# A change to a kernel

A Trainium2 kernel in Tile. Each change is traced through the code before it is run; then its result is given, and at the end why.

## The inputs

From the reference program:

~~~python
D_MODEL = 1024
BATCH = 1
SEQ = 1024
DEPTH = 1
GRID_W = 64
CTX_LEN = 256
MLSTM_HEADS = 4
MLSTM_DH = 128
MLSTM_W = MLSTM_HEADS * MLSTM_DH
MLSTM_CHUNK = 64
QK_CONV = 3
N_GATES = 4 * MLSTM_HEADS
ATTN_HEADS = 8
KV_HEADS = 2
ATTN_DH = 64
ATTN_W = ATTN_HEADS * ATTN_DH
KV_W = KV_HEADS * ATTN_DH
GQA_GROUP = ATTN_HEADS // KV_HEADS
WINDOW = 128
ATTN_BLOCK = 128
ROPE_BASE = 10000.0
ROPE_AXIS_PAIRS = ATTN_DH // 4
MIX_W = MLSTM_W + ATTN_W
IN_SPLITS = (2 * MLSTM_W, 3 * MLSTM_W, 4 * MLSTM_W, 4 * MLSTM_W + N_GATES,
             4 * MLSTM_W + N_GATES + ATTN_W, 4 * MLSTM_W + N_GATES + ATTN_W + KV_W)
IN_COLS = 4 * MLSTM_W + N_GATES + ATTN_W + 2 * KV_W
D_FF = 2816
FFN_CONV = 3
EPS = 1e-6
kernel_name = 'hymba_mlstm_swa_convglu_dit'
_drawn_inputs = setup_inputs
def setup_inputs(seed: int = 0) -> dict:
    key = jax.random.key(seed)
    ks = jax.random.split(key, 20)
    nrm = lambda k, shape, s: jax.random.normal(k, shape, jnp.float32) * s
    f_bias = jnp.linspace(3.0, 6.0, MLSTM_HEADS, dtype=jnp.float32)
    zero_h = jnp.zeros((MLSTM_HEADS,), jnp.float32)
    gate_base = jnp.stack([zero_h, f_bias, zero_h, f_bias]).reshape(-1)
    return {
        'x': nrm(ks[0], (BATCH, SEQ, D_MODEL), 1.0),
        'c': nrm(ks[1], (BATCH, D_MODEL), 1.0),
        'ctx': nrm(ks[2], (BATCH, CTX_LEN, D_MODEL), 1.0),
        'c_ctx': nrm(ks[3], (D_MODEL,), 1.0),
        'w_ada': nrm(ks[4], (DEPTH, D_MODEL, 6 * D_MODEL), 0.5 * D_MODEL ** -0.5),
        'b_ada': nrm(ks[5], (DEPTH, 6 * D_MODEL), 0.02),
        'norm_mix': 1.0 + nrm(ks[6], (DEPTH, D_MODEL), 0.02),
        'norm_ffn': 1.0 + nrm(ks[7], (DEPTH, D_MODEL), 0.02),
        'w_in': nrm(ks[8], (DEPTH, D_MODEL, IN_COLS), D_MODEL ** -0.5),
        'gate_b': gate_base[None, :] + nrm(ks[9], (DEPTH, N_GATES), 0.1),
        'qk_conv_w': nrm(ks[10], (DEPTH, QK_CONV, 2 * MLSTM_W), QK_CONV ** -0.5),
        'qk_conv_b': nrm(ks[11], (DEPTH, 2 * MLSTM_W), 0.02),
        'mlstm_norm': 1.0 + nrm(ks[12], (DEPTH, MLSTM_W), 0.02),
        'attn_sink': nrm(ks[13], (DEPTH, ATTN_HEADS), 0.5),
        'w_out': nrm(ks[14], (DEPTH, MIX_W, D_MODEL), MIX_W ** -0.5),
        'w_up': nrm(ks[15], (DEPTH, D_MODEL, 2 * D_FF), D_MODEL ** -0.5),
        'ffn_conv_w': nrm(ks[16], (DEPTH, FFN_CONV, D_FF), FFN_CONV ** -0.5),
        'ffn_conv_b': nrm(ks[17], (DEPTH, D_FF), 0.02),
        'w_down': nrm(ks[18], (DEPTH, D_FF, D_MODEL), D_FF ** -0.5),
        'final_norm': 1.0 + nrm(ks[19], (D_MODEL,), 0.02),
    }
def setup_inputs(seed=0):
    import zlib
    import numpy as np
    out = dict(_drawn_inputs(seed))
    spreads = {}
    factors = {'ctx': 3.172,
     'norm_mix': 8.0,
     'norm_ffn': 8.0,
     'qk_conv_b': 173.944,
     'mlstm_norm': 32.398,
     'attn_sink': 8.0,
     'ffn_conv_b': 23.414,
     'final_norm': 22.655}
    for name, (base, spread) in spreads.items():
        noise = np.random.default_rng([zlib.crc32(name.encode()), seed]).standard_normal(out[name].shape)
        drawn = base * np.exp(spread * noise) if base else spread * noise
        out[name] = jnp.asarray(drawn.astype(out[name].dtype))
    for name, factor in factors.items():
        out[name] = (out[name] * factor).astype(out[name].dtype)
    return out
~~~

## The kernel

This version passes the check below. Parts that the changes do not touch are left out, as marked.

~~~python
from contextlib import ExitStack
import numpy as np
import concourse.bass as bass
import concourse.tile as tile
from concourse import mybir
F32 = mybir.dt.float32
F32R = mybir.dt.float32r
BF16 = mybir.dt.bfloat16
AF = mybir.ActivationFunctionType
ALU = mybir.AluOpType
AX = mybir.AxisListType
PSUM = bass.MemoryType.PSUM
DRAM = bass.MemoryType.DRAM
P = 128
D = 1024
KT = D // P
SEQ = 1024
CTX = 256
NL = SEQ // P
NC = CTX // P
NCH = NL + NC
H = 4
DH = 128
AH = 8
KVH = 2
ADH = 64
FF = 2816
NF = FF // P
EPS = 1e-6
BIG = 1e30
XW = 272
PB = 6
RATE = 1.4
RATE3 = 0.37
QB = 2
GC = (-1, 1, 3, 5)
NA = 1
LAG = 2
LW3 = 12
FN = 7
TN = 5
SA = 2
LW = 5
WBS = (4, 4, 5, 6)
HB = 2
CUT = 4
MV = ((1, 3), (3,), (1, 3))
SP = {}
# ... lines 49 to 53 left out
NSP = _o
RW = {}
# ... lines 56 to 59 left out
NRW = _o
def build(tc, I, out, dbg=None):
    nc = tc.nc
    dbg = dbg or {}
    V, S, G, T = nc.vector, nc.scalar, nc.gpsimd, nc.tensor
    top = ExitStack()
    cp = top.enter_context(tc.tile_pool(name="cp", bufs=1))
    ident = cp.tile([P, P], F32, name="ident")
    identr = cp.tile([P, P], F32R, name="identr")
    identb = cp.tile([P, P], BF16, name="identb")
    ones = cp.tile([P, P], F32, name="ones")
    amask = cp.tile([P, 2, P], BF16, name="amask")
    nsink = cp.tile([P, AH], F32, name="nsink")
    sp = cp.tile([P, NSP], F32, name="sp")
    ada2 = cp.tile([P, 32], F32, name="ada2")
    scc = cp.tile([P, KT], F32, name="scc")
    eps_t = cp.tile([P, 1], F32, name="eps_t")
    cp.tile([P, 24], F32, name="pad")
    def spc(n, i=0, w=1):
        a = SP[n][0] + i
        return sp[:, a:a + w]
    def rwc(n, i=0, w=None):
        a, b = RW[n]
        return rw[:, a + i:(b if w is None else a + i + w)]
    nc.sync.dma_start(sp[:], I["sp"])
    nc.sync.dma_start(ident[:], I["cst"][:, 0])
    def dump(name, ap):
        if name in dbg:
            nc.sync.dma_start(dbg[name], ap)
    kvp = top.enter_context(tc.tile_pool(name="kvp", bufs=1, space=DRAM))
    kv_d = kvp.tile([NCH, P, 2 * P], F32, name="kv_d")
    q_d = kvp.tile([NL, P, AH, P], F32, name="q_d")
    row_d = kvp.tile([32, P], F32, name="row_d")
    x2_d = [kvp.tile([P, D], F32, name=f"x2_d{b}") for b in range(NL)]
    act_d = [kvp.tile([P, SEQ], F32, name=f"act_d{m}") for m in range(NF)]
    rstk = ExitStack()
    rp = rstk.enter_context(tc.tile_pool(name="rp", bufs=1, side="right"))
    ym = rp.tile([P, NL, 512], F32, name="ym")
    p1 = ExitStack()
    hps = [p1.enter_context(tc.tile_pool(name=f"hp{n}", bufs=1)) for n in range(2)]
    hl = [[hps[n].tile([P, KT, 512], F32R, name=f"hl{n}{i}") for i in range(2)] for n in range(2)]
    cstk = ExitStack()
    sr = cstk.enter_context(tc.tile_pool(name="sr", bufs=2, side="right"))
    hcp = cstk.enter_context(tc.tile_pool(name="hcp", bufs=1, side="right"))
    hc = [hcp.tile([P, KT, CTX], F32R, name=f"hc{i}") for i in range(2)]
    def hsl(part, kt, c):
        if c < NC:
            return hc[part][:, kt, c * P:(c + 1) * P]
        c -= NC
        return hl[c // 4][part][:, kt, c % 4 * P:(c % 4 + 1) * P]
    st = p1.enter_context(tc.tile_pool(name="st", bufs=2))
    def load_split(src, w, rawf=None):
        hi, lo = (st.tile([P, KT, XW], F32R, name=n, tag=n)[:].rearrange("p a b -> p (a b)")[:, :KT * w]
                  .rearrange("p (k f) -> p k f", k=KT) for n in ("wh", "wl"))
        for q in range(2):
            ks = slice(4 * q, 4 * q + 4)
            raw = rawf() if rawf else sr.tile([P, 4, XW], F32, name="wr", tag="wr")
            nc.sync.dma_start(raw[:, :, :w], src[:, ks, :])
            S.copy(hi[:, ks, :w], raw[:, :, :w])
            V.tensor_tensor(out=lo[:, ks, :w], in0=raw[:, :, :w], in1=hi[:, ks, :w].bitcast(F32), op=ALU.subtract)
        return hi, lo
    pdk, pkk, plk, pa_ = (ExitStack() for _ in range(4))
    pd = pdk.enter_context(tc.tile_pool(name="pd", bufs=2, space=PSUM, side="right"))
    pk = pkk.enter_context(tc.tile_pool(name="pk", bufs=1, space=PSUM))
    pl = plk.enter_context(tc.tile_pool(name="pl", bufs=4, space=PSUM))
    xp = p1.enter_context(tc.tile_pool(name="xp", bufs=2))
    gates = xp.tile([P, NCH, 16], F32, name="gates", bufs=1)
    tri = xp.tile([P, 2, P], F32, name="tri", bufs=1)
    bigr = xp.tile([P, 2, P], F32R, name="bigr", bufs=1)
    rw = xp.tile([P, 536], F32, name="rw", bufs=1)
    rope = xp.tile([P, 2, NL, ADH], F32, name="rope", bufs=1)
    p0 = ExitStack()
    xt = p0.enter_context(tc.tile_pool(name="xt", bufs=1))
    xin = p0.enter_context(tc.tile_pool(name="xin", bufs=3))
    xT = xt.tile([P, KT, NCH * P], F32, name="xT")
    ssum = xt.tile([P, NCH], F32, name="ssum")
    rstd = xt.tile([P, NCH], F32, name="rstd")
    sc = xt.tile([P, 2 * KT], F32, name="sc")
    arow = xt.tile([2, 2048], F32, name="arow")
    modG = xt.tile([P, KT, 2], F32, name="modG")
    modS = xt.tile([P, KT, 2], F32, name="modS")
    V.memset(eps_t[:], EPS)
    V.memset(ones[:], 1.0)
    V.tensor_scalar(out=spc("qkc", 0, 32), in0=spc("qkc", 0, 32), scalar1=0.5, scalar2=None, op0=ALU.mult)
    S.activation(sc[:], spc("c", 0, 2 * KT), AF.Silu)
    V.tensor_copy(scc[:], sc[:].rearrange("p (k j) -> p k j", j=2)[:, :, 0])
    def x_tile(c):
        xi = xin.tile([P, D], F32, name="xi", tag="xi")
        src = I["ctx"][c * P:(c + 1) * P, :] if c < NC else I["x"][(c - NC) * P:(c - NC + 1) * P, :]
        nc.sync.dma_start(xi[:], src)
        jk = xin.tile([P, D], BF16, name="jk", tag="jk", bufs=1)
# ... lines 151 to 153 left out
        V.tensor_scalar(out=xi[:], in0=xi[:], scalar1=rstd[:, c:c + 1], scalar2=None, op0=ALU.mult)
        for q in range(2):
            pt = pl.tile([P, 4, P], F32, name="pt", tag="l")
# ... lines 157 to 160 left out
    def bc(ap, n):
        return ap.unsqueeze(2).broadcast_to([ap.shape[0], ap.shape[1], n])
    pas = {}
    def ada_piece(n, q, cut=1):
        if q == 0:
            pas[n] = pd.tile([P, 512], F32, name="pa", tag="d")
        pa = pas[n][:2]
        wt = st.tile([P, KT, XW], F32R, name="wt", tag=("wh", "wl")[q])
# ... lines 169 to 179 left out
    def scalars(half):
        pmt = pl.tile([P, 512], F32, name="pm", tag="l")
        pm = pmt[:, 0:16].rearrange("p (i j c) -> p i j c", i=2, j=4)
        for i in range(2):
            for j in range(4):
                o_ = 1024 * i + 512 * half + j * P
                T.transpose(pm[:, i, j, :], arow[:, o_:o_ + P], ident[:2, :2])
        k4 = slice(4 * half, 4 * half + 4)
        V.tensor_tensor(out=modS[:, k4], in0=pm[:, 0], in1=bc(spc("bsh_a", 4 * half, 4), 2), op=ALU.add)
        V.tensor_tensor(out=modG[:, k4], in0=pm[:, 1], in1=bc(spc("bsc_a", 4 * half, 4), 2), op=ALU.add)
        V.scalar_tensor_tensor(out=modG[:, k4], in0=modG[:, k4], scalar=1.0, in1=bc(spc("nmix", 4 * half, 4), 2),
                               op0=ALU.add, op1=ALU.mult)
    def modulate(half, grp):
        t0, w, j, dst = ((0, 256, 1, hc), (256, 512, 0, hl[0]), (768, 512, 0, hl[1]))[grp]
        for kt in range(4 * half, 4 * half + 4):
            hh = xin.tile([P, 512], F32, name="hh", tag="hh", bufs=HB)
            eng = V if kt % 4 in MV[grp] else G
            eng.tensor_scalar(out=hh[:, :w], in0=xT[:, kt, t0:t0 + w], scalar1=modG[:, kt, j:j + 1],
                              scalar2=modS[:, kt, j:j + 1], op0=ALU.mult, op1=ALU.add)
            S.copy(dst[0][:, kt, 0:w], hh[:, :w])
            V.tensor_tensor(out=dst[1][:, kt, 0:w], in0=hh[:, :w],
                            in1=dst[0][:, kt, 0:w].bitcast(F32), op=ALU.subtract)
# ... lines 202 to 219 left out
    bigf = xin.tile([P, D], F32, name="bigf", tag="xi")[:].rearrange("p (a b c) -> p a b c", a=4, b=2)
# ... lines 221 to 224 left out
    V.tensor_scalar(out=rwc("gain"), in0=rwc("gain"), scalar1=0.5, scalar2=None, op0=ALU.mult)
# ... lines 226 to 229 left out
    V.tensor_scalar(out=nsink[:], in0=rwc("sink"), scalar1=-1.0, scalar2=None, op0=ALU.mult)
    p0.close()
    mstk = ExitStack()
    gp = mstk.enter_context(tc.tile_pool(name="gp", bufs=1))
    qk = mstk.enter_context(tc.tile_pool(name="qk", bufs=2))
    tp = mstk.enter_context(tc.tile_pool(name="tp", bufs=2))
    astk = ExitStack()
    ap2 = astk.enter_context(tc.tile_pool(name="ap2", bufs=2))
    def mm3(ps, st_hi, st_lo, mv_hi, mv_lo, first, last):
        T.matmul(ps, st_hi, mv_hi, start=first, stop=False)
        T.matmul(ps, st_hi, mv_lo, start=False, stop=False)
        T.matmul(ps, st_lo, mv_hi, start=False, stop=last)
    for c in range(NCH):
        px = pd.tile([P, 512], F32, name="px", tag="d")
        for kt in range(KT):
            mm3(px[:, :XW], hsl(0, kt, c), hsl(1, kt, c), wX[0][:, kt, :], wX[1][:, kt, :], kt == 0, kt == KT - 1)
        V.tensor_tensor(out=gates[:, c, :], in0=px[:, 0:16], in1=rwc("gate_b"), op=ALU.add)
        kv = xp.tile([P, 2 * P], F32, name="kv", tag="kv", bufs=3)
        if c < NC:
            S.copy(kv[:], px[:, 16:XW])
        else:
            S.copy(kv[:, P:], px[:, 16 + P:XW])
            kr = xp.tile([P, P], F32, name="kr", tag="kr")
            S.copy(kr[:], px[:, 16:16 + P])
            ta = xp.tile([P, 2, P], F32, name="ta", tag="ta", bufs=1)
# ... lines 255 to 263 left out
    def g80(name, dt=F32):
        return gp.tile([P, 2, NCH, H], dt, name=name)
# ... lines 266 to 269 left out
    rr = gp.tile([40, 2, P], F32, name="rr")
    cm = gp.tile([40, 2, P], F32, name="cm")
    dg = gp.tile([40, 2, 40], F32, name="dg")
# ... lines 273 to 275 left out
    M_ = lf
# ... lines 277 to 279 left out
    def gate_chain():
# ... lines 281 to 283 left out
        V.scalar_tensor_tensor(out=fl(e_), in0=fl(z), scalar=-1.0, in1=fl(z), op0=ALU.mult, op1=ALU.min)
        S.activation(fl(e_), fl(e_), AF.Exp)
        V.tensor_scalar(out=fl(u_), in0=fl(e_), scalar1=2.0, scalar2=None, op0=ALU.add)
        V.reciprocal(fl(u_), fl(u_))
        V.tensor_tensor(out=fl(e_), in0=fl(e_), in1=fl(u_), op=ALU.mult)
        V.tensor_tensor(out=fl(u_), in0=fl(e_), in1=fl(e_), op=ALU.mult)
        V.tensor_scalar(out=fl(pz), in0=fl(u_), scalar1=1.0 / 15, scalar2=None, op0=ALU.mult)
        for k in (13, 11, 9, 7, 5, 3):
            V.scalar_tensor_tensor(out=fl(pz), in0=fl(pz), scalar=1.0 / k, in1=fl(u_), op0=ALU.add, op1=ALU.mult)
        V.scalar_tensor_tensor(out=fl(pz), in0=fl(pz), scalar=1.0, in1=fl(e_), op0=ALU.add, op1=ALU.mult)
        V.tensor_scalar(out=fl(z), in0=fl(z), scalar1=0.0, scalar2=None, op0=ALU.min)
        V.scalar_tensor_tensor(out=fl(lf), in0=fl(pz), scalar=-2.0, in1=fl(z), op0=ALU.mult, op1=ALU.add)
        yield
        pg = pl.tile([P, 512], F32, name="pg", tag="l")
# ... lines 298 to 302 left out
        V.tensor_tensor(out=fl(a_), in0=fl(li), in1=fl(cum), op=ALU.subtract)
        yield
        pr = pl.tile([P, 512], F32, name="pr", tag="l")
# ... lines 306 to 310 left out
        V.tensor_scalar(out=dg[:, 0], in0=ident[:40, :40], scalar1=cm[:, 0, P - 1:P], scalar2=None, op0=ALU.mult)
        V.tensor_scalar(out=dg[:, 1], in0=ident[:40, :40], scalar1=cm[:, 1, 0:1], scalar2=None, op0=ALU.mult)
        yield
        pc = pl.tile([P, 512], F32, name="pc", tag="l")
# ... lines 315 to 325 left out
        V.tensor_tensor(out=fl(M_), in0=fl(m0), in1=fl(cmx), op=ALU.max)
        V.tensor_copy(fl(mh), fl(M_))
        V.tensor_tensor(out=fl(ml), in0=fl(M_), in1=fl(mh).bitcast(F32), op=ALU.subtract)
        V.tensor_tensor(out=fl(gi), in0=fl(m0), in1=fl(M_), op=ALU.subtract)
        S.activation(fl(gi), fl(gi), AF.Exp)
        V.scalar_tensor_tensor(out=fl(gfl), in0=fl(cum), scalar=-1.0, in1=fl(M_), op0=ALU.mult, op1=ALU.subtract)
        V.tensor_scalar(out=fl(gfl), in0=fl(gfl), scalar1=88.0, scalar2=None, op0=ALU.min)
        S.activation(fl(gfl), fl(gfl), AF.Exp)
        V.tensor_tensor(out=fl(gw), in0=fl(a_), in1=fl(me), op=ALU.subtract)
        S.activation(fl(gw), fl(gw), AF.Exp)
        V.tensor_scalar(out=fl(gw), in0=fl(gw), scalar1=float(DH) ** -0.5, scalar2=None, op0=ALU.mult)
        V.tensor_tensor(out=fl(gd), in0=fl(m0), in1=fl(me), op=ALU.subtract)
        S.activation(fl(gd), fl(gd), AF.Exp)
        yield
    def conv(dst, ps, w, cb):
        S.activation(dst, ps[:, :w], AF.Identity, bias=spc("qkc", cb + 3), scale=spc("qkc", cb + 1))
        V.scalar_tensor_tensor(out=dst[:, 1:w], in0=ps[:, 0:w - 1], scalar=spc("qkc", cb), in1=dst[:, 1:w],
                               op0=ALU.mult, op1=ALU.add)
        V.scalar_tensor_tensor(out=dst[:, 0:w - 1], in0=ps[:, 1:w], scalar=spc("qkc", cb + 2), in1=dst[:, 0:w - 1],
                               op0=ALU.mult, op1=ALU.add)
    def silu(dst, ps, w):
        S.activation(ps[:, :w], dst, AF.Tanh)
        V.scalar_tensor_tensor(out=dst, in0=ps[:, :w], scalar=1.0, in1=dst, op0=ALU.add, op1=ALU.mult)
    marks = []
    def heads():
        return (qk.tile([P, NCH * P], F32, name="kT", tag="kT"), qk.tile([P, SEQ], F32, name="qT", tag="qT"),
                qk.tile([P, NCH, DH + 1], F32, name="va", tag="va"))
    def dense(h, wkq, wvo, kT, qT, va):
        def kq(which):
            pp = pk.tile([P, SEQ], F32, name="pp", tag="pp")
            pc_ = pd.tile([P, 512], F32, name="pc_", tag="d") if which == 0 else None
# ... lines 357 to 378 left out
        def vo(b):
            pv = pd.tile([P, 512], F32, name="pv", tag="d")
            for kt in range(KT):
                mm3(pv[:, :256], hsl(0, kt, NC + b), hsl(1, kt, NC + b), wvo[0][0][:, kt, :256], wvo[0][1][:, kt, :256],
                    kt == 0, kt == KT - 1)
                if kt % 2:
                    yield 0.64
            S.copy(va[:, NC + b, 0:DH], pv[:, 0:DH])
            marks.append(V.tensor_copy(ym[:, b, h * DH:(h + 1) * DH], pv[:, DH:2 * DH]).ins)
            while later:
                silu(*later.pop())
# ... lines 390 to 393 left out
        pc_ = pd.tile([P, 512], F32, name="pc_", tag="d")
# ... lines 395 to 399 left out
        vct = xp.tile([P, CTX], F32, name="vct", tag="kv", bufs=3)
# ... lines 401 to 404 left out
        pt = pl.tile([P, 512], F32, name="pt", tag="l")
# ... lines 406 to 417 left out
    def mlstm(h, kT, qT, va):
        cbk = tp.tile([P, NL, DH + 1], F32, name="cbk", tag="cbk", bufs=1)
        kwf = tp.tile([P, NCH - 1, DH], F32, name="kwf", tag="kwf", bufs=1)
        hid = tp.tile([P, NL, DH], F32, name="hid", tag="hid", bufs=1)
        hss = tp.tile([P, NL], F32, name="hss", tag="hss")
# ... lines 423 to 426 left out
        def tr(c):
            pn = pl.tile([P, 512], F32, name="pn", tag="l")
            T.transpose(pn[:, 0:P], kT[:, c * P:(c + 1) * P], ident[:])
            kwb = None
            if c != NC:
                kwb = tp.tile([P, DH], F32, name="kwb", tag="kwb", bufs=3)
                kins[0] = S.activation(kwb[:], pn[:, 0:P], AF.Copy, scale=g1(gw, 1, c)).ins
            if c < NCH - 1:
                V.tensor_scalar(out=kwf[:, c], in0=pn[:, 0:P], scalar1=g1(gw, 0, c), scalar2=None, op0=ALU.mult)
            return pn, kwb
# ... lines 437 to 441 left out
        for i, c in enumerate(order[1][:-1]):
# ... lines 443 to 448 left out
            if c == 1:
                nx = tp.tile([P, E1], F32, name="cst", tag="cst")[:]
# ... lines 451 to 471 left out
        def step(c, ps):
            T.matmul(ps, kwf[:, c], va[:, c], start=True, stop=True)
            nx = tp.tile([P, E1], F32, name="cst", tag="cst")
            if cf[0] is None:
                V.tensor_copy(nx[:], ps)
            else:
                V.scalar_tensor_tensor(out=nx[:], in0=cf[0], scalar=g1(gd, 0, c), in1=ps, op0=ALU.mult, op1=ALU.add)
            cf[0] = nx[:]
        def first(c):
            b = c - NC
            dm = tp.tile([P, 4, P], F32R, name="dm", tag="dm")
# ... lines 483 to 485 left out
            pe = pl.tile([P, 512], F32, name="pe", tag="l")
# ... lines 487 to 491 left out
            ee = tp.tile([P, 2, P], F32, name="ee", tag="ee")
# ... lines 493 to 497 left out
        def second(c, ee):
            b = c - NC
            qs = qT[:, b * P:(b + 1) * P]
            pj = pl.tile([P, 512], F32, name="pj", tag="l")
            pi = pl.tile([P, 512], F32, name="pi", tag="l")
# ... lines 503 to 508 left out
            nm = tp.tile([P, 2, E1], F32, name="nm", tag="nm")
# ... lines 510 to 512 left out
            dn = tp.tile([P, 2], F32, name="dn", tag="dn")
# ... lines 514 to 520 left out
        for c in range(NC):
            pn = pl.tile([P, 512], F32, name="pn", tag="l")
# ... lines 523 to 532 left out
        def finish():
            S.activation(hss[:], hss[:], AF.Sqrt, bias=eps_t[:], scale=1.0 / DH)
            V.reciprocal(hss[:], hss[:])
            for b in range(NL):
                V.scalar_tensor_tensor(out=yv[:, b], in0=hid[:, b], scalar=hss[:, b:b + 1], in1=yv[:, b],
                                       op0=ALU.mult, op1=ALU.mult)
# ... lines 539 to 542 left out
    onesr = gp.tile([P, P], F32R, name="onesr")
    V.tensor_copy(onesr[:], ones[:])
    def ada_second(n):
        acc = ap2.tile([P, 512], F32, name="acc", tag="acc")
        for kt in range(KT):
            w2 = ap2.tile([P, 512], F32, name="w2", tag="w2")
# ... lines 549 to 555 left out
        pq = pl.tile([P, 512], F32, name="pq", tag="l")
        for j in range(4):
            T.matmul(pq[:, j:j + 1], acc[:, j * P:(j + 1) * P], ones[:, 0:1], start=True, stop=True)
        V.tensor_tensor(out=ada2[:, 4 * n:4 * n + 4], in0=pq[:, 0:4], in1=spc("b2", 4 * n, 4), op=ALU.add)
        yield
    def ada_next():
        if ada_todo:
            g = ada_second(ada_todo.pop(0))
            next(g)
            if ada_prev:
                next(ada_prev.pop())
            ada_prev.append(g)
        elif ada_prev:
            next(ada_prev.pop())
    def row(i):
        return row_d[8 * i:8 * i + 8, :].rearrange("(o a) b -> o (a b)", o=1).broadcast_to([P, D])
    def kprep(c):
        kb = xp.tile([P, KVH, 2, ADH], F32, name="kb", tag="kv", bufs=3)
        for i in range(2):
            nc.sync.dma_start(kb[:, :, i], kv_d[c][:, 0:P].rearrange("p (g e) -> p g e", g=KVH))
        yield
        pt = pO.tile([P, 512], F32, name="po", tag="o") if c % 2 else pU.tile([P, 2 * P], F32, name="u", tag="u")
        for g in range(KVH):
            T.transpose(pt[:, g * P:(g + 1) * P], kb[:, g].rearrange("p a e -> p (a e)"), ident[:])
        pv = pt[:, 0:256].rearrange("p (g s) -> p g s", g=KVH)
        hi, lo = (kT2[i][:, :, c * P:(c + 1) * P] for i in range(2))
        S.copy(hi, pv)
        V.tensor_tensor(out=lo, in0=pv, in1=hi.bitcast(F32), op=ALU.subtract)
    def qproj(i, b):
        px = pd.tile([P, 512], F32, name="px", tag="d")
# ... lines 586 to 590 left out
        if i == 0:
            zs.append(pq.tile([P, 2, 2 * P], F32, name="z", tag="p_", bufs=PB, padded_shape=[P, 2, 320]))
        qt = zs[b][:, i]
        S.activation(qt, px[:, :256], AF.Copy, scale=float(ADH) ** -0.5)
        ta = xp.tile([P, 2 * P], F32, name="ta3", tag="ta", bufs=1)
        q4 = qt.rearrange("p (h e) -> p h e", h=4)
        rp_ = lambda j: rope[:, j, b].unsqueeze(1).broadcast_to([P, 4, ADH])
        G.tensor_tensor(out=ta[:].rearrange("p (h e) -> p h e", h=4), in0=q4, in1=rp_(1), op=ALU.mult)
        V.tensor_tensor(out=q4, in0=q4, in1=rp_(0), op=ALU.mult)
        tv = ta[:].rearrange("p (a s j) -> p a s j", s=2, j=16)
        qv = qt.rearrange("p (a s j) -> p a s j", s=2, j=16)
        G.tensor_tensor(out=qv[:, :, 0], in0=qv[:, :, 0], in1=tv[:, :, 1], op=ALU.subtract)
        G.tensor_tensor(out=qv[:, :, 1], in0=qv[:, :, 1], in1=tv[:, :, 0], op=ALU.add)
    def qtrans(i, b):
        qs = pq.tile([P, 4, 2, ADH], F32R, name="qs", tag="qs", bufs=3)
        qh = zs[b][:, i].rearrange("p (h e) -> p h e", h=4)
        S.copy(qs[:, :, 0], qh)
        V.tensor_tensor(out=qs[:, :, 1], in0=qh, in1=qs[:, :, 0].bitcast(F32), op=ALU.subtract)
        yield
        pt = pl.tile([P, 512], F32, name="pt", tag="l")
        for j in range(4):
            T.transpose(pt[:, j * P:(j + 1) * P].bitcast(F32R), qs[:, j].rearrange("p a e -> p (a e)"), identr[:])
        QT = pq.tile([P, 4, P], F32R, name="QTo", tag="QTo", bufs=2)
        S.copy(QT[:], pt[:].rearrange("p (j q) -> p j q", j=4))
        nc.sync.dma_start(q_d[b][:, 4 * i:4 * i + 4, :], QT[:].bitcast(F32))
    def load_wo(kt, eng, pool, tag=None):
        raw = wm.tile([P, D], F32, name="wor", tag="wor", bufs=2)
        nc.sync.dma_start(raw[:], I["w_out"][kt * P:(kt + 1) * P, :])
        eng.tensor_tensor(out=raw[:], in0=raw[:], in1=rga[:], op=ALU.mult)
        hi, lo = (w4(F32R, "wo4") if tag else pool.tile([P, D], F32R, name=f"wo{n}{kt}") for n in "hl")
        S.copy(hi[:], raw[:])
        V.tensor_tensor(out=lo[:], in0=raw[:], in1=hi[:].bitcast(F32), op=ALU.subtract)
        return hi, lo
    def load_vv(k):
        raw = wm.tile([P, D], F32, name="wor", tag="wor", bufs=2)
        rv = raw[:, 0:5 * P].rearrange("p (c e) -> p c e", c=5)
        nc.sync.dma_start(rv, kv_d[5 * k:5 * k + 5, :, P:].rearrange("c p e -> p c e"))
        rv = rv.rearrange("p c (g e) -> p c g e", g=KVH)
        vh, vl = (vv[:, 5 * k:5 * k + 5, :, j * ADH:(j + 1) * ADH] for j in range(2))
        S.copy(vh, rv)
        V.tensor_tensor(out=vl, in0=rv, in1=vh.bitcast(F32), op=ALU.subtract)
    QTs = {}
    def load_q(b):
        QTs[b] = wm.tile([P, AH, P], F32R, name="QT", tag="QT", bufs=2)
        return nc.sync.dma_start(QTs[b][:].bitcast(F32), q_d[b]).ins
    zs, wos, kgens, loads = [], [], [], []
    qpend = []
    def push(g):
        next(g)
        qpend.append(g)
        if len(qpend) > LAG:
            next(qpend.pop(0), 0)
    qseq = [(i, b) for h_ in range(2) for i in range(2) for b in range(4 * h_, 4 * h_ + 4)]
    def qgen():
        for t, (i, b) in enumerate(qseq):
            yield from qproj(i, b)
            if t:
                push(qtrans(*qseq[t - 1]))
            for _ in range(-(-len(kgens) // max(2 * NL - 1 - t, 1))):
                push(kgens.pop(0))
            if loads:
                loads.pop(0)()
            if t == 2 * NL - 2:
                load_q(0)
# ... lines 655 to 670 left out
    for h in range(H):
# ... lines 672 to 674 left out
        else:
            wq = [load_split(I["w_q"][0], 256)]
            late = lambda: wq.append(load_split(I["w_q"][1], 256, lambda: pq.tile([P, 4, 256], F32, name="wr", tag="rga")))
# ... lines 678 to 680 left out
            prw = pl.tile([P, 512], F32, name="prw", tag="l")
            T.transpose(prw[:32, 0:P], ada2[:], ident[:])
            arw = ap2.tile([P, 512], F32, name="arw", tag="w2")
# ... lines 684 to 687 left out
            pq = rstk.enter_context(tc.tile_pool(name="pq", bufs=1, side="right"))
# ... lines 689 to 692 left out
        with tc.manual_schedule(engines={mybir.EngineType.PE}):
            rate = RATE if nh else RATE3
            for n, _ in enumerate(mlstm(h, *cur)):
                if n == (LW if nh else LW3):
                    late()
                    if h == H - 1:
                        rga = pq.tile([P, D], F32, name="rga", tag="rga")
# ... lines 700 to 709 left out
            if nh is None:
                mstk.close()
                plk.close()
                pl = pT = pa_.enter_context(tc.tile_pool(name="pT", bufs=2, space=PSUM))
                pO = pa_.enter_context(tc.tile_pool(name="pO", bufs=1, space=PSUM))
                pU = pa_.enter_context(tc.tile_pool(name="pU", bufs=1, space=PSUM))
                wm = rstk.enter_context(tc.tile_pool(name="wm", bufs=1, side="right"))
                kT2 = [wm.tile([P, KVH, NCH * P], F32R, name=f"kT2{i}") for i in range(2)]
                vv = wm.tile([P, NCH, KVH, P], F32R, name="vv")
# ... lines 719 to 729 left out
    yp = p2.enter_context(tc.tile_pool(name="yp", bufs=1))
    yTa = yp.tile([P, 4, SEQ], F32, name="yTa")
    wop = p2.enter_context(tc.tile_pool(name="wop", bufs=1))
    pb_ = ExitStack()
    t3 = pb_.enter_context(tc.tile_pool(name="t3", bufs=2, reuse_waits="tile"))
    xs = {}
    lastk = ExitStack()
    lw = lastk.enter_context(tc.tile_pool(name="lw", bufs=6))
    w4 = lambda dt, n: lw.tile([P, D], dt, name=n, tag="w4")
    x2t = lambda: lw.tile([P, D], F32, name="x2", tag="x2", bufs=2)
    t2 = pa_.enter_context(tc.tile_pool(name="t2", bufs=2))
    def wout_m(b):
        pt = pT.tile([P, 512], F32, name="pt", tag="l")
# ... lines 743 to 745 left out
        ph = t2.tile([P, 512], F32R, name="ymh", tag="ymh", bufs=1)
        pl_ = t2.tile([P, 512], F32R, name="yml", tag="yml", bufs=1)
        S.copy(ph[:], pt[:])
        yield
        V.tensor_tensor(out=pl_[:], in0=pt[:], in1=ph[:].bitcast(F32), op=ALU.subtract)
# ... lines 751 to 753 left out
        for n in range(2):
            ns = slice(512 * n, 512 * n + 512)
            po = pO.tile([P, 512], F32, name="po", tag="o")
# ... lines 757 to 764 left out
    def wout_f(b):
        bs = slice(b * P, (b + 1) * P)
        yh = t2.tile([P, 4, P], F32R, name="yh", tag="ymh", bufs=1)
        yl = t2.tile([P, 4, P], F32R, name="yl", tag="yml", bufs=1)
        xb = t3.tile([P, D], F32, name="x2", tag="x2")
# ... lines 770 to 773 left out
        V.tensor_tensor(out=yl[:], in0=yTa[:, :, bs], in1=yh[:].bitcast(F32), op=ALU.subtract)
        yield
        for n in range(2):
            ns = slice(512 * n, 512 * n + 512)
            po = pO.tile([P, 512], F32, name="po", tag="o")
# ... lines 779 to 785 left out
    class Pair:
        def __init__(self, b, g, r):
            self.b, self.g, self.r = b, g, r
            self.lb, self.hb = max(b - 1, 0), min(b + 1, NL - 1)
            self.nb = self.hb - self.lb + 1
            self.nk = CTX + self.nb * P
            self.nkb = 2 + self.nb
            self.h0 = 4 * g + 2 * r
            self.nm, self.ss = (t2.tile([P, 2], F32, name=n, tag=n, bufs=4) for n in ("nm2", "ss"))
            self.p, self.sv, self.pt, self.ph, self.pl = [None] * 2, [None] * 2, [None] * 3, [None] * 3, [None] * 3
        def S(self, j):
            b, g, nb = self.b, self.g, self.nb
            QT = QTs[b]
            h = self.h0 + j
            sps = pSs[j][0].tile([P, 1024], F32, name="sps", tag=pSs[j][1])
# ... lines 801 to 811 left out
        def mxo(self, j):
            V.tensor_reduce(out=self.nm[:, j:j + 1], in_=self.sv[j], axis=AX.X, op=ALU.max, negate=True)
            V.tensor_tensor(out=self.nm[:, j:j + 1], in0=self.nm[:, j:j + 1], in1=nsink[:, self.h0 + j:self.h0 + j + 1],
                             op=ALU.min)
        def ex(self, j):
            self.p[j] = pq.tile([P, 640], F32, name="p_", tag="p_", bufs=PB)
            S.activation(self.p[j][:, :self.nk], self.sv[j], AF.Exp, bias=self.nm[:, j:j + 1], scale=1.0,
                         accum_out=self.ss[:, j:j + 1])
        def nrm(self):
            sk = t2.tile([P, 2], F32, name="sk", tag="sk", bufs=4)
            V.tensor_tensor(out=sk[:], in0=self.nm[:], in1=nsink[:, self.h0:self.h0 + 2], op=ALU.subtract)
            S.activation(sk[:], sk[:], AF.Exp)
            V.tensor_tensor(out=self.ss[:], in0=self.ss[:], in1=sk[:], op=ALU.add)
            V.reciprocal(self.ss[:], self.ss[:])
            for j in range(2):
                w = slice(0, self.nk)
                G.tensor_scalar(out=self.p[j][:, w], in0=self.p[j][:, w], scalar1=self.ss[:, j:j + 1],
                                scalar2=1.0, op0=ALU.mult, op1=ALU.mult)
        def kr(self, i):
            return range(2 * i, min(2 * i + 2, self.nkb))
        def tr(self, i):
            if not self.kr(i):
                return
            self.pt[i] = pT.tile([P, 512], F32, name="pt", tag="l")
            for kk, kb in enumerate(self.kr(i)):
                for j in range(2):
                    T.transpose(self.pt[i][:, (2 * kk + j) * P:(2 * kk + j + 1) * P], self.p[j][:, kb * P:(kb + 1) * P],
                                ident[:])
        def hi(self, i):
            w = len(self.kr(i)) * 2 * P
            if w:
                self.ph[i] = pq.tile([P, 512], F32R, name="ph", tag="qs", bufs=3)
                S.copy(self.ph[i][:, :w], self.pt[i][:, :w])
        def lo(self, i):
            w = len(self.kr(i)) * 2 * P
            if w:
                self.pl[i] = pq.tile([P, 512], F32R, name="pl_", tag="QTo", bufs=2)
                V.tensor_tensor(out=self.pl[i][:, :w], in0=self.pt[i][:, :w], in1=self.ph[i][:, :w].bitcast(F32),
                                op=ALU.subtract)
        def pv(self, i):
            if i == 0:
                self.u = pU.tile([P, 2 * P], F32, name="u", tag="u")
            last = self.nkb - 1
            for m, part in enumerate((self.ph, self.pl)):
                for kk, kb in enumerate(self.kr(i)):
                    c = kb if kb < NC else self.lb + kb
                    T.matmul(self.u[:], vv[:, c, self.g], part[i][:, kk * 2 * P:(kk + 1) * 2 * P],
                             start=kb + m == 0, stop=kb == last and m == 1)
        def y1(self):
            self.ut = t2.tile([P, P], F32, name="ut", tag="ut", bufs=2)
            S.copy(self.ut[0:64], self.u[64:128, 0:P])
            S.copy(self.ut[64:128], self.u[0:64, P:2 * P])
        def y2(self):
            u, ut = self.u, self.ut
            yf = yTa[:, 2 * self.g + self.r, self.b * P:(self.b + 1) * P]
            V.tensor_tensor(out=yf[0:64], in0=u[0:64, 0:P], in1=ut[0:64], op=ALU.add)
            V.tensor_tensor(out=yf[64:128], in0=u[64:128, P:2 * P], in1=ut[64:128], op=ALU.add)
# ... lines 869 to 876 left out
    pSs = [(pk, "pp"), (pa_.enter_context(tc.tile_pool(name="pS", bufs=1, space=PSUM, side="right")), "s")]
    pairs = [(b, g, r) for b in range(NL) for g in range(KVH) for r in range(2)]
    live = {}
    fill = [wout_m(b) for b in range(1, NL)] + [wout_f(b) for b in range(NA)]
    rate = (13 * 7 + 12 * NA) / (8.0 * (len(pairs) + 2))
    null = type("N", (), {"__getattr__": lambda s, n: (lambda *a: None)})()
    for t in range(len(pairs) + 2):
        blk, sub = divmod(t, 4)
        if sub == 0 and blk < NL:
            if blk + 1 < NL:
                lq = load_q(blk + 1)
            for kt in range(4, 8):
                if WBS[kt - 4] == blk:
                    with tc.issue_after(lq):
                        wos.append(load_wo(kt, G, wop))
        def slot(k=1.0):
            global_debt[0] += rate * k
            while fill and global_debt[0] >= 1.0:
                global_debt[0] -= 1.0
                try:
                    next(fill[0])
                except StopIteration:
                    fill.pop(0)
# ... lines 900 to 903 left out
        A = live.get(t, null)
        B = live.get(t - 1, null)
        C = live.get(t - 2, null)
# ... lines 907 to 909 left out
        C.tr(0)
        C.hi(0)
        A.mxo(0)
        slot()
        C.lo(0)
        A.S(1)
        slot()
        A.ex(0)
        C.tr(1)
        C.hi(1)
        A.mxo(1)
        slot()
        C.lo(1)
        C.pv(0)
        slot()
        A.ex(1)
        C.tr(2)
        C.hi(2)
        slot()
        C.lo(2)
        C.pv(1)
        slot()
# ... lines 932 to 944 left out
    eW = top.enter_context(tc.tile_pool(name="eW", bufs=1, side="right", reuse_waits="tile"))
    hbp = rst2.enter_context(tc.tile_pool(name="hbp", bufs=1, side="right", reuse_waits="tile"))
    hB = [hbp.tile([P, 7, 4, 512], F32R, name=f"hB{i}") for i in range(2)]
    tbk = ExitStack()
    tbp = tbk.enter_context(tc.tile_pool(name="tbp", bufs=1, side="right", reuse_waits="tile"))
    B11, B21, B22, T1, T2, T3, T4 = range(7)
    def split2(hi, lo, src):
        S.copy(hi, src)
        V.tensor_tensor(out=lo, in0=src, in1=hi.bitcast(F32), op=ALU.subtract)
    er = eW.tile([P, 2, 512], F32, name="er")
    e0 = [eW.tile([P, 2, 512], F32R, name=f"e0{n}") for n in "hl"]
    nc.sync.dma_start(er[:], I["w_up"][0, :, 0:2].rearrange("p q k f -> p q (k f)"))
    split2(e0[0][:], e0[1][:], er[:])
    flat = lambda a: a[:].rearrange("p a b -> p (a b)")
    pu = ExitStack()
    pA = pu.enter_context(tc.tile_pool(name="pA", bufs=2, space=PSUM, reuse_waits="tile"))
    pTk = ExitStack()
    pT = pTk.enter_context(tc.tile_pool(name="pT2", bufs=4, space=PSUM, reuse_waits="tile"))
    pOk = ExitStack()
    pO = pOk.enter_context(tc.tile_pool(name="pO2", bufs=2, space=PSUM, reuse_waits="tile"))
    ys, hns, rs, pts, raws, tbs = ({} for _ in range(6))
    sub = lambda e, o, x, y: e.tensor_tensor(out=o, in0=x, in1=y, op=ALU.subtract)
    yslice = lambda b: yTa[:, :, b * P:(b + 1) * P]
    def ysplit_h(b, eng=G):
        ys[b] = [t3.tile([P, 4, P], F32R, name=f"y{n}", tag=f"y{n}", bufs=3 if n == "h" else 2) for n in "hl"]
        eng.copy(ys[b][0][:], yslice(b)) if eng is S else eng.tensor_copy(ys[b][0][:], yslice(b))
    def ysplit_l(b):
        sub(V, ys[b][1][:], yslice(b), ys[b][0][:].bitcast(F32))
    def load_x(b):
        xs[b] = t3.tile([P, D], F32, name="x2", tag="x2")[:]
        nc.sync.dma_start(xs[b], x2_d[b][:])
    def wout_n(b, n):
        ns = slice(512 * n, 512 * n + 512)
        po = pO.tile([P, 512], F32, name="po", tag="o")
        yh, yl = ys[b]
        for kt in range(4):
            mm3(po[:], yh[:, kt], yl[:, kt], wos[4 + kt][0][:, ns], wos[4 + kt][1][:, ns], kt == 0, kt == 3)
        return lambda: V.tensor_tensor(out=xs[b][:, ns], in0=po[:], in1=xs[b][:, ns], op=ALU.add)
    def sq(b, n):
        if n == 0:
            hns[b] = t3.tile([P, D], F32, name="hn", tag="hn")
            rs[b] = t3.tile([P, 3], F32, name="r2", tag="r2")
        ns = slice(512 * n, 512 * n + 512)
        S.activation(hns[b][:, ns], xs[b][:, ns], AF.Square, accum_out=rs[b][:, n:n + 1])
        if n == 0:
            V.tensor_scalar(out=rs[b][:, 2:3], in0=rs[b][:, 0:1], scalar1=1.0 / D, scalar2=EPS, op0=ALU.mult, op1=ALU.add)
        else:
            S.activation(rs[b][:, 0:1], rs[b][:, 1:2], AF.Sqrt, bias=rs[b][:, 2:3], scale=1.0 / D)
    def norm_b(b, halves=False):
        V.reciprocal(rs[b][:, 0:1], rs[b][:, 0:1])
        if halves:
            S.activation(hns[b][:, 0:512], xs[b][:, 0:512], AF.Copy, scale=rs[b][:, 0:1])
            V.tensor_scalar(out=hns[b][:, 512:D], in0=xs[b][:, 512:D], scalar1=rs[b][:, 0:1], scalar2=None, op0=ALU.mult)
        else:
            S.activation(hns[b][:], xs[b], AF.Copy, scale=rs[b][:, 0:1])
    def trans(b):
        w = 2 if b == 4 else 4
        pts[b] = [pT.tile([P, 4, P], F32, name="pt", tag="t") for _ in range(KT // w)]
        for kt in range(KT):
            T.transpose(pts[b][kt // w][:, kt % w], hns[b][:, kt * P:(kt + 1) * P], ident[:])
    def evac(b):
        w = KT // len(pts[b])
        raws[b] = (tbp.tile([P, 2, 4, P], F32, name="raw00") if b == 0 else
                   er[:].rearrange("p a (k t) -> p a k t", k=4) if b == 4 else
                   tbp.tile([P, 2, 4, P], F32, name="raw", tag=f"raw{b // 4}", bufs=2 - b // 4))
        for kt in (4, 5, 6, 7, 0, 1, 2, 3) if b == 4 else range(KT):
            ga, sh = ada2[:, 16 + kt:17 + kt], ada2[:, 8 + kt:9 + kt]
            o, i_ = raws[b][:, kt // 4, kt % 4], pts[b][kt // w][:, kt % w]
            if kt // w % 2 == 0:
                S.activation(o, i_, AF.Identity, bias=sh, scale=ga)
            else:
                V.tensor_scalar(out=o, in0=i_, scalar1=ga, scalar2=sh, op0=ALU.mult, op1=ALU.add)
    def split(eng, b, blk, w, src):
        ts = slice(b % 4 * P, b % 4 * P + P)
        hi, lo = (hB[i][:, blk:blk + w, :, ts] for i in range(2))
        S.copy(hi, src)
        sub(eng, lo, src, hi.bitcast(F32))
    def sum1(b):
        sub(V, raws[b - 4][:, 0], raws[b][:, 0], raws[b - 4][:, 0])
    def sum2(b):
        tbs[b] = tbp.tile([P, 1, 4, P], F32, name="tb", tag="tb", bufs=2)
        sub(V, tbs[b][:, 0], raws[b][:, 1], raws[b - 4][:, 0])
    def sum34(b):
        sub(G, raws[b][:, 0], raws[b][:, 1], raws[b][:, 0])
        sub(G, raws[b - 4][:, 1], raws[b - 4][:, 1], tbs[b][:, 0])
    split_t1 = lambda b: split(V, b, T1, 1, raws[b - 4][:, 0:1])
    split_t2 = lambda b: split(V, b, T2, 1, tbs[b][:])
    def split34(b):
        split(V, b, T3, 1, raws[b][:, 0:1])
        split(V, b, T4, 1, raws[b - 4][:, 1:2])
    def prod(ps, wt, j, blk, first, last, kts=range(4)):
        for kt in kts:
            ks = slice(kt * P, kt * P + P)
            for (sw, part) in ((0, 0), (0, 1), (1, 0)):
                T.matmul(ps[:], wt[sw][:, j, ks], hB[part][:, blk, kt, :], start=first and kt == 0 and sw + part == 0,
                         stop=last and kt == 3 and sw == 1, skip_group_check=not first)
    load_x(1)
    order = [1, 5, 2, 6, 3, 7, 4]
# ... lines 1043 to 1047 left out
    ysplit_l(1)
    sq(0, 0)
    sq(0, 1)
    norm_b(0)
    load_x(5)
    late = None
    last = order[-1]
    for i, b in enumerate(order):
        prev = order[i - 1] if i else None
        pp = order[i - 2] if i > 1 else 0 if i == 1 else None
        add0 = wout_n(b, 0)
        if prev is not None:
            sq(prev, 1)
        if pp is not None:
            evac(pp)
        if prev is not None:
            norm_b(prev)
        if i + 2 < len(order):
# ... lines 1066 to 1068 left out
        if pp is not None and pp < 4:
            split(V if b == last else G, pp, B11, 2, raws[pp][:])
        if late and b != last:
            late()
            late = None
        add0()
        sq(b, 0)
        if pp is not None and pp >= 4:
            sum1(pp)
            sum2(pp)
            sum34(pp)
            split(V, pp, B22, 1, raws[pp][:, 1:2])
            split_t1(pp)
            split_t2(pp)
            late = lambda a=pp: split34(a)
        add1 = wout_n(b, 1)
        trans(prev if i else 0)
        add1()
        nc.sync.dma_start(x2_d[b][:], xs[b])
        if i + 2 < len(order):
            load_x(order[i + 2])
    ps_a = pA.tile([P, 512], F32, name="pa", tag="a")
    prod(ps_a, e0, 0, B11, True, True)
    sq(4, 1)
    norm_b(4, True)
    late()
    evac(7)
# ... lines 1096 to 1098 left out
    a0p = top.enter_context(tc.tile_pool(name="a0p", bufs=1, reuse_waits="tile"))
    ar0 = a0p.tile([P, 512], F32, name="ar0")
    a0 = [a0p.tile([P, 512], F32R, name=f"a0{n}") for n in "hl"]
    f = ExitStack()
    fr = f.enter_context(tc.tile_pool(name="fr", bufs=1, reuse_waits="tile"))
    fw = f.enter_context(tc.tile_pool(name="fw", bufs=5, reuse_waits="tile"))
    add = lambda e, o, x, y: e.tensor_tensor(out=o, in0=x, in1=y, op=ALU.add)
    def load_R(m):
        R = fr.tile([P, 7, 512], F32, name="R", tag="R")
        nc.sync.dma_start(R[:, 0:4], I["w_up"][m].rearrange("p q k f -> p q (k f)"))
        return R
    def wsplit(R, i, w, eng=V):
        wt = [fw.tile([P, w, 512], F32R, name=f"w{n}{w}", tag=f"w{n}{w}", bufs=5 if w == 2 else 2) for n in "hl"]
        S.copy(wt[0][:], R[:, i:i + w])
        sub(eng, wt[1][:], R[:, i:i + w], wt[0][:].bitcast(F32))
        return wt
    def load_up(m):
        R = load_R(m)
        add(V, R[:, 4], R[:, 3], R[:, 2])
        sub(V, R[:, 5], R[:, 4], R[:, 0])
        sub(G, R[:, 3], R[:, 0], R[:, 3])
        sub(G, R[:, 6], R[:, 1], R[:, 5])
        return [wsplit(R, 0, 2), wsplit(R, 4, 2), wsplit(R, 2, 2), wsplit(R, 6, 1)]
    R = load_R(0)
    add(G, R[:, 4], R[:, 3], R[:, 2])
    sub(G, R[:, 5], R[:, 4], R[:, 0])
    sub(G, R[:, 6], R[:, 1], R[:, 5])
    ps_a2 = pA.tile([P, 512], F32, name="pa2", tag="a")
    prod(ps_a2, e0, 1, B21, True, True, (0, 1))
    trans(4)
    prod(ps_a2, e0, 1, B21, True, True, (2, 3))
    split(V, 7, B22, 1, raws[7][:, 1:2])
    sum1(7)
    wB = wsplit(R, 6, 1, V)
    evac(4)
    split(V, 4, B22, 1, raws[4][:, 1:2])
    sum1(4)
    wS = wsplit(R, 4, 2, G)
# ... lines 1137 to 1143 left out
    pB = pu.enter_context(tc.tile_pool(name="pB", bufs=6, space=PSUM, reuse_waits="tile"))
    newp = lambda pool, n, t: pool.tile([P, 512], F32, name=n, tag=t)
    ps0 = {n: newp(pB, "p" + n, "b") for n in "fcbed"}
    prod(ps0["f"], wB, 0, B22, True, True)
    prod(ps0["c"], wS, 0, T1, True, True)
    prod(ps0["b"], wS, 1, T2, True, True)
    sub(G, R[:, 3], R[:, 0], R[:, 3])
    sum34(7)
    sum34(4)
    wA = wsplit(R, 2, 2, V)
    split34(7)
    split34(4)
    prod(ps0["e"], wA, 1, T3, True, True)
    prod(ps0["d"], wA, 0, T4, True, True)
    fence.__exit__(None, None, None)
    tbk.close()
    fs = f.enter_context(tc.tile_pool(name="fs", bufs=2, reuse_waits="tile"))
    def upm(m, W):
        w = lambda i: spc("ffc", 4 * m + i)
        h1, h2_ = slice(0, 512), slice(512, 1024)
        u2 = fs.tile([P, 512], F32, name="u2", tag="u2")
        u3 = fs.tile([P, 512], F32, name="u3", tag="u3", bufs=1)
        av = fs.tile([P, SEQ], F32, name="av", tag="av", bufs=1)
        vt = fs.tile([P, 512], F32, name="vt", tag="vt", bufs=1)
        tt = fs.tile([P, SEQ], F32, name="tt", tag="tt")
        if m == 0:
            a, (c_, b_, f_, e_, d_) = ar0, (ps0[n] for n in "cbfed")
            u2b = fs.tile([P, 512], F32, name="u2b", tag="u2")
            S.copy(ar0[:], ps_a[:])
            add(V, u2[:], b_[:], ar0[:])
            add(V, ar0[:], ps_a2[:], ar0[:])
            add(V, u2b[:], f_[:], u2[:])
            add(V, u3[:], e_[:], u2[:])
# ... lines 1177 to 1179 left out
        else:
            sn = fs.tile([P, 512], F32, name="sn", tag="sn")
            a = newp(pA, "pa", "a")
            prod(a, W[0], 0, B11, True, True)
            S.copy(sn[:], a[:])
            c_, b_ = newp(pB, "pc", "b"), newp(pB, "pb", "b")
            prod(b_, W[1], 1, T2, True, True)
            add(V, u2[:], b_[:], sn[:])
            prod(c_, W[1], 0, T1, True, True)
            e_ = newp(pB, "pe", "b")
            prod(e_, W[2], 1, T3, True, True)
            add(V, u3[:], e_[:], u2[:])
            add(V, av[:, h2_], c_[:], u3[:])
            prod(a, W[0], 1, B21, False, True)
            d_ = newp(pB, "pd", "b")
            prod(d_, W[2], 0, T4, True, True)
            add(V, av[:, h1], d_[:], u3[:])
            prod(c_, W[3], 0, B22, False, True)
            add(V, vt[:], c_[:], u2[:])
        S.activation(tt[:], av[:], AF.Identity, bias=w(3), scale=w(1))
        V.scalar_tensor_tensor(out=tt[:, 1:], in0=av[:, 0:SEQ - 1], scalar=w(0), in1=tt[:, 1:], op0=ALU.mult, op1=ALU.add)
        V.scalar_tensor_tensor(out=tt[:, 0:SEQ - 1], in0=av[:, 1:], scalar=w(2), in1=tt[:, 0:SEQ - 1], op0=ALU.mult,
                               op1=ALU.add)
        S.activation(tt[:], tt[:], AF.Gelu_apprx_tanh)
        V.tensor_tensor(out=tt[:, h1], in0=a[:], in1=tt[:, h1], op=ALU.mult)
        G.tensor_tensor(out=tt[:, h2_], in0=vt[:], in1=tt[:, h2_], op=ALU.mult)
        return nc.sync.dma_start(act_d[m][:], tt[:]).ins
    def fetch(m, half, raw, wd, ar, ac):
        nc.sync.dma_start(raw, I["w_down"][m * P:(m + 1) * P, :])
        split2(wd[0], wd[1], raw)
        nc.sync.dma_start(ar[:], act_d[m][:, 512 * half:512 * half + 512])
        split2(ac[0][:], ac[1][:], ar[:])
        return wd, ac
    W = None
    for m in range(NF):
        nW = load_up(m + 1) if m + 1 < NF else None
        stored = upm(m, W)
        W = nW
        if m == NF - 3:
            wd0, ac0 = fetch(0, 0, flat(er), [flat(e) for e in e0], ar0, a0)
    f.close()
    rst2.close()
    g = ExitStack()
    gr = g.enter_context(tc.tile_pool(name="gr", bufs=4, reuse_waits="tile"))
    gw = g.enter_context(tc.tile_pool(name="gw", bufs=8, reuse_waits="tile"))
    go = g.enter_context(tc.tile_pool(name="go", bufs=2, reuse_waits="tile"))
    gfr = go.tile([P, D], F32, name="gfr", bufs=1)
    fnr = go.tile([P, D], F32, name="fnr", bufs=1)
    def load_dn(m, half):
        if m + half == 0:
            return wd0, ac0
        raw = gr.tile([P, D], F32, name="dr", tag="dr")
        wd = [gw.tile([P, D], F32R, name=f"d{n}", tag=f"d{n}") for n in "hl"]
        ar = gr.tile([P, 512], F32, name="ar", tag="ar")
        ac = [gw.tile([P, 512], F32R, name=f"a{n}", tag=f"a{n}") for n in "hl"]
        return fetch(m, half, raw[:], [w[:] for w in wd], ar, ac)
    HEAD, TAIL = 4, 5
    def finale(b, acc, last):
        xb = go.tile([P, D], F32, name="x2", tag="x2")
        with tc.issue_after(stored):
            nc.sync.dma_start(xb[:], x2_d[b][:])
        jk = go.tile([P, D], F32, name="jk2", tag="jk2", bufs=1)
        r2 = go.tile([P, 2], F32, name="r2", tag="r2")
        o = go.tile([P, D], F32, name="o", tag="o")
        for n in range(2):
            ns = slice(512 * n, 512 * n + 512)
            V.tensor_tensor(out=o[:, ns], in0=acc[n][:], in1=gfr[:, ns], op=ALU.mult)
            V.tensor_tensor(out=o[:, ns], in0=o[:, ns], in1=xb[:, ns], op=ALU.add)
            if last:
                S.activation(jk[:, ns], o[:, ns], AF.Square, accum_out=r2[:, n:n + 1])
        if last:
            G.tensor_tensor(out=r2[:, 0:1], in0=r2[:, 0:1], in1=r2[:, 1:2], op=ALU.add)
        else:
            S.activation(jk[:], o[:], AF.Square, accum_out=r2[:, 0:1])
        S.activation(r2[:, 0:1], r2[:, 0:1], AF.Sqrt, bias=eps_t[:], scale=1.0 / D)
        V.reciprocal(r2[:, 0:1], r2[:, 0:1])
        for ns in ((slice(0, 512), slice(512, D)) if last else (slice(0, D),)):
            V.scalar_tensor_tensor(out=o[:, ns], in0=o[:, ns], scalar=r2[:, 0:1], in1=fnr[:, ns], op0=ALU.mult, op1=ALU.mult)
            nc.sync.dma_start(out[b * P:(b + 1) * P, ns], o[:, ns])
    for half in range(2):
        accs, wds = {}, {}
        def mm(b, m):
            if m not in wds:
                wds[m] = load_dn(m, half)
            wd, ac = wds[m]
            if b not in accs:
                accs[b] = [(pA if 2 * b + n >= 6 else pB).tile([P, 512], F32, name="pd_", tag="a" if 2 * b + n >= 6 else "b")
                           for n in range(2)]
            js = slice(b * P, b * P + P)
            for n in range(2):
                ns = slice(512 * n, 512 * n + 512)
                mm3(accs[b][n][:], ac[0][:, js], ac[1][:, js], wd[0][:, ns], wd[1][:, ns], m == 0, m == NF - 1)
# ... lines 1272 to 1282 left out
        for m in range(NF - TAIL, NF):
            if m not in wds:
                wds[m] = load_dn(m, half)
        for b in range(4):
# ... lines 1287 to 1320 left out
    def put(n, a):
        sp[:, SP[n][0]:SP[n][1]] = a
# ... lines 1323 to 1352 left out
def kernel(**inputs):
# ... lines 1354 to 1358 left out
    for n, a in packed.items():
        a = np.ascontiguousarray(a)
        arrays[f"in_{n}_dram"] = a
        aps[n] = nc.dram_tensor(f"in_{n}_dram", a.shape, mybir.dt.from_np(a.dtype), kind="ExternalInput").ap()
    o = nc.dram_tensor("out_0_dram", (SEQ, D), F32, kind="ExternalOutput").ap()
# ... lines 1364 to 1368 left out
~~~

## The check

Each version is built for the chip and then run in the instruction-level simulator with its race detector on. The run must end, and the outputs must be finite and agree with the reference within bounds. A version can fail by a data race, a semaphore race, a deadlock, NaN or inf, wrong values, a read of memory that it has not written, or a refusal by the build. The simulator fills memory that was never written with NaN and refuses most reads of bytes that still belong to an earlier tile. Tile gives a tile its slot at its first write; tiles of one tag take their slots in the order in which the code first writes them, while other ready work may be reordered; a deadlock over slots is found when the kernel is built.

## Change 1, to the kernel above

~~~diff
--- before.py
+++ after.py
@@ -1014,11 +1014,12 @@
                 S.activation(o, i_, AF.Identity, bias=sh, scale=ga)
             else:
                 V.tensor_scalar(out=o, in0=i_, scalar1=ga, scalar2=sh, op0=ALU.mult, op1=ALU.add)
-    def split(eng, b, blk, w, src):
+    def split(eng, b, blk, w, src, defer=False):
         ts = slice(b % 4 * P, b % 4 * P + P)
         hi, lo = (hB[i][:, blk:blk + w, :, ts] for i in range(2))
         S.copy(hi, src)
-        sub(eng, lo, src, hi.bitcast(F32))
+        rest = lambda: sub(eng, lo, src, hi.bitcast(F32))
+        return rest if defer else rest()
     def sum1(b):
         sub(V, raws[b - 4][:, 0], raws[b][:, 0], raws[b - 4][:, 0])
     def sum2(b):
@@ -1066,13 +1067,14 @@
             ysplit_h(order[i + 2])
         if i + 1 < len(order):
             ysplit_l(order[i + 1])
-        if pp is not None and pp < 4:
-            split(V if b == last else G, pp, B11, 2, raws[pp][:])
+        lo = split(V if b == last else G, pp, B11, 2, raws[pp][:], True) if pp is not None and pp < 4 else None
+        add0()
+        sq(b, 0)
+        if lo:
+            lo()
         if late and b != last:
             late()
             late = None
-        add0()
-        sq(b, 0)
         if pp is not None and pp >= 4:
             sum1(pp)
             sum2(pp)
@@ -1089,10 +1091,11 @@
             load_x(order[i + 2])
     ps_a = pA.tile([P, 512], F32, name="pa", tag="a")
     prod(ps_a, e0, 0, B11, True, True)
+    evac(7)
     sq(4, 1)
     norm_b(4, True)
     late()
-    evac(7)
+    trans(4)
     pOk.close()
     pb_.close()
     p2.close()
@@ -1124,9 +1127,7 @@
     sub(G, R[:, 5], R[:, 4], R[:, 0])
     sub(G, R[:, 6], R[:, 1], R[:, 5])
     ps_a2 = pA.tile([P, 512], F32, name="pa2", tag="a")
-    prod(ps_a2, e0, 1, B21, True, True, (0, 1))
-    trans(4)
-    prod(ps_a2, e0, 1, B21, True, True, (2, 3))
+    prod(ps_a2, e0, 1, B21, True, True)
     split(V, 7, B22, 1, raws[7][:, 1:2])
     sum1(7)
     wB = wsplit(R, 6, 1, V)
~~~

### Trace

1. The diff, hunk by hunk.
 - `split` gains `defer`. With it, the `hi` copy is issued at once and the `lo` subtract is returned as a closure. It touches `hB` and the source.
 - In the loop, the B11 split of `raws[pp]` defers its `lo` until after `add0()` and `sq(b, 0)`. `late()` also moves behind those two calls.
 - After the loop, `evac(7)` moves ahead of `sq(4, 1)`, `norm_b(4, True)` and `late()`. It touches `pts[7]`, the tile `raws[7]` (tag `raw1`), and `ada2`.
 - `trans(4)` moves up to just after `late()`, before `pOk.close()` and `pb_.close()`. It touches `hns[4]` and four tiles of tag `t`.
 - The product into `ps_a2` becomes a single call over `range(4)`.

2. `split`. Without `defer`, `return rest if defer else rest()` runs the subtract at once, and every such caller ignores the value. With `defer`, `hi`, `lo`, `src` and `eng` are locals of that call, so the closure keeps the right slices. Operands are unchanged: SBUF on V or G with an F32 bitcast of `hi`. No legality question arises.

3. The deferred `lo`, by trips over `order = [1, 5, 2, 6, 3, 7, 4]`.
 - i = 0: `pp` is None, so `lo` is None.
 - i = 1: b = 5, pp = 0. `evac(0)` precedes the split, and `lo` runs on G after `sq(5, 0)`.
 - i = 2: b = 2, pp = 1.
 - i = 4: b = 3, pp = 2. `lo` runs, then `late()`, which is `split34(5)`.
 - i = 6: b = 4, pp = 3. `lo` runs on V because `b == last`.
 Could `raws[1]` be overwritten before its deferred read? `sum1(5)` writes `raws[1][:, 0]` at i = 3, one trip after `lo` was issued at i = 2, so the write-after-read is tracked in code order. `add0` writes `xs[b]` and `sq` writes `hns[b]`; neither touches `raws[pp]` or `hB`. At i = 1, `split(..., B11, ...)` names `raws[0]`, a separate tile `raw00`. This place closes.

4. `late()` inside the loop.
 - i = 3: pp = 5, so `late = lambda a=pp: split34(a)` stands for 5.
 - i = 4: b = 3 is not `last`, so it runs and `late` becomes None.
 - i = 5: pp = 6, and `late` stands for 6.
 - i = 6: `b == last`, so `if late and b != last` is false.
 The `late()` after the loop is therefore `split34(6)`, still pending when the loop ends.

5. What `split34(6)` reads: `split(V, b, T3, 1, raws[b][:, 0:1])` reads `raws[6][:, 0:1]`, and the second line reads `raws[2][:, 1:2]`. Each is an `S.copy` followed by a subtract on V. So `raws[6]` is live until both instructions of the first line have run.

6. What `evac(7)` allocates: `tbp.tile([P, 2, 4, P], F32, name="raw", tag=f"raw{b // 4}", bufs=2 - b // 4)`. For b = 7, `b // 4` is 1, so the tag is `raw1` and `bufs` is 2 − 1 = 1. For b = 6 the tag and count are the same. Tiles 5, 6 and 7 thus take turns in one slot.
 For 5 to 6, `raws[5]` is last read by `split34(5)` at i = 4, and `evac(6)` comes at i = 5: code order agrees with slot order.
 For 6 to 7 the old order was `late()` then `evac(7)`. The new order is `evac(7)` and, after it, `late()`.

7. Does the new order give stale data or a wait that cannot end? The slot goes to `raws[7]` at its first write, after `raws[6]` is released, and a release depends on all accessors of the tile. So overwritten data is not the outcome. The first write is `evac(7)`'s `S.activation(o, i_, AF.Identity, ...)` for kt = 0 (`kt // w % 2 == 0` with w = 4). That Scalar instruction waits for `split34(6)`, whose `S.copy(hi, src)` is a Scalar instruction written later in the code.
 If Scalar instructions keep code order, the activation waits for a copy queued behind itself. The Trainium skill states that the Scalar queue is strict FIFO, so nothing frees it.

8. Can the scheduler place the copy first? Outside a manual schedule, other ready work may be reordered. The copy's inputs come from `sum34(6)` at i = 5, so it would be ready. Whether it may move depends on the region closed by `fence.__exit__(None, None, None)`. The line that opens `fence` is left out. What is printed is that the region ends after `prod(ps0["d"], ...)`, so it may well span this stretch. An earlier region names its engines as `tc.manual_schedule(engines={mybir.EngineType.PE})`. If `fence` pins Scalar or Vector, the cycle is certain; if it pins PE alone or nothing, the copy can move ahead. This remains conditional.

9. The Vector side. `evac(7)` for kt = 4 to 7 uses `V.tensor_scalar` into `raws[7]`, which needs the same slot. The `lo` subtract of `split34(6)` on V follows it in code order. So Vector order alone would also close the cycle.

10. The PE side. `trans(4)` uses w = 2 and takes 8 // 2 = 4 tiles of tag `t`, all four banks of `pT2`. `pts[3]` holds two, read by `evac(3)` at i = 6; `pts[7]` holds two, read by `evac(7)`. The latter precedes `trans(4)` in code, so the slots come free if `evac(7)` runs. If `evac(7)` is stuck, `trans(4)` and the later products are stuck behind it. `hns[4]` is written by `norm_b(4, True)` before `trans(4)`, in both halves.

11. The `ps_a2` product. With `kts=range(4)`, `start` holds at kt = 0 on the first part, and `stop` at kt = 3 with sw = 1, the same matmuls as the two calls. `evac(4)` still follows `trans(4)`, and its target `er` was last read by the split at its load. These close.

12. Weighing. The deferral, the transposes and the product hold. The fault met first is at `evac(7)`: a one-slot tag is asked for `raws[7]` while a later-coded `split34(6)` still has to read `raws[6]`. If Scalar or Vector keeps code order in the fenced region, the build should find a deadlock over the slot. The alternative is that the scheduler is free to lift the two `split34(6)` instructions, in which case the version passes. The forecast is a deadlock, with that reservation.

Verdict before the run: it deadlocks (chance of passing: 30 in 100).

### Result

The version deadlocked.

~~~text
DeadlockException: Deadlock detected!
Tile raw_8370 (needed by I-8371, InstActivation from kernel.py::1014) is waiting for a slot of tag 'raw1' of pool 'tbp' (bufs=1); all of that tag's slots are held by raw_8246.
Tile R_8559 (needed by I-8560, InstDMACopy from kernel.py::1111) is waiting for a slot of tag 'R' (without tag= or offset=, a tile's tag is its name) of pool 'fr' (bufs=1); all of that tag's slots are held by R_8416.
If the tiles on a line above must be live at the same time, raise bufs= for their tag or give some of them another tag.
  line 1365, in kernel: with tile.TileContext(nc) as tc:
~~~

## Trying a fix

Steps 6 and 7 found it: the `raw1` slot (`bufs=1`) is held by `raw_8246`, likely `raws[6]`, and `evac(7)` asks for it as `raw_8370` before `split34(6)`. Waiting tile `R_8559` is likely downstream. The repair must issue `late()` before `evac(7)`.

~~~diff
--- before.py
+++ after.py
@@ -1092,8 +1092,8 @@
     ps_a = pA.tile([P, 512], F32, name="pa", tag="a")
     prod(ps_a, e0, 0, B11, True, True)
+    late()
     evac(7)
     sq(4, 1)
     norm_b(4, True)
-    late()
     trans(4)
     pOk.close()
~~~

`split34(6)` now precedes `evac(7)`, so every reader of `raws[6]` is queued before `raws[7]` asks for the slot. Its inputs come from trip i = 5, and `evac(7)` reads transposes already issued, so neither waits on `sq(4, 1)`. `trans(4)` still finds its four `t` tiles freed by `evac(3)` and `evac(7)`. The remaining risk is a later wait, hidden by the first, across the left-out lines. Chance of passing: 88 in 100.

The patched version passed the check.

The run confirms the order in the simulator; the patched version was not run on a chip. The patch cures the fault and keeps the rest of the change: `evac(7)` stays ahead of `sq(4, 1)` and `trans(4)` stays early. It gives up only the placing of `split34(6)` behind `norm_b(4, True)`. The deferral, the moved transposes and the merged product passed together, and no run tested one alone. The try's "must" is too strong: the message also offers a larger `bufs=` for `raw1` or another tag. Neither was tried, and the room for a second tile is not shown.

## Why change 1 failed

The rule is Tile's: a slot frees only after all accessors of its tile, so no first write of the next tile in a one-slot tag may stand ahead, in the order that the engines keep, of an access to the previous tile. In the passing kernel `late()` stood before `evac(7)`, which put the last readers of `raws[6]` ahead of the slot request; the change put them behind it.

On a chip. The build stops while the instructions are being ordered, so no program exists and nothing reaches a chip.

The trace in hindsight. Steps 6 and 7 decided it, and step 4's finding that `late` stays pending for 6 after the loop holds. Step 8 rested on the left-out line that opens `fence`, and left open whether the scheduler could lift the copy ahead. The result settles that it did not lift both `split34(6)` instructions; which engine's order held them, Scalar, Vector or both, is not shown. The message's second line, on tag `R`, was not foreseen and is likely a consequence: it was gone once the order was mended.

To carry over. When a call that first writes a tile is moved up, list every access to the tile whose slot it takes (in a one-slot tag, the previous tile of that tag), those held in a stored closure included. Check that none of them now waits behind the moved call, in an order that an engine keeps or through a dependency.
